# A change to a kernel

A Trainium2 kernel in raw Bass. Each change is traced through the code before it is run; then its result is given, and at the end why.

## The inputs

From the reference program:

~~~python
D_MODEL = 1024
BATCH = 1
SEQ = 256
DEPTH = 1
DEC_BATCH = 8
DEC_SEQ = 1
PAST_LEN = 2048
PAGE_SIZE = 128
N_META = 16
D_POOL = D_MODEL // 2
N_POOL_GROUPS = 4
POOL_GROUP = D_POOL // N_POOL_GROUPS
POOL_WINDOWS = (2, 4, 8, 16)
POOL_BUF = max(POOL_WINDOWS) - 1
D_CONV = D_MODEL // 2
CONV_WIDTH = 3
CONV_BUF = CONV_WIDTH - 1
D_IN_PROJ = D_POOL + 3 * D_CONV + 2 * D_MODEL
N_EXPERTS = 32
TOP_K = 4
D_FF = D_MODEL
SWIGLU_LIMIT = 7.0
SWIGLU_ALPHA = 1.702
MOE_BLOCK = 128
RMS_EPS = 1e-5
kernel_name = 'hybrid_pool_shortconv_moe_step'
_drawn_inputs = setup_inputs
def setup_inputs(seed: int = 0) -> dict:
    key = jax.random.key(seed)
    ks = jax.random.split(key, 24)
    n = jax.random.normal
    f32 = jnp.float32
    return {
        'x_prompt': n(ks[0], (BATCH, SEQ, D_MODEL), f32),
        'x_sample': n(ks[1], (DEC_BATCH, DEC_SEQ, D_MODEL), f32),
        'state_pool': n(ks[2], (DEPTH, DEC_BATCH, POOL_BUF, D_POOL), f32),
        'state_conv': n(ks[3], (DEPTH, DEC_BATCH, CONV_BUF, D_CONV), f32),
        'meta_tokens': n(ks[4], (N_META, D_MODEL), f32),
        'g_mix': 1.0 + 0.01 * n(ks[5], (DEPTH, D_MODEL), f32),
        'w_in': n(ks[6], (DEPTH, D_MODEL, D_IN_PROJ), f32) * D_MODEL ** -0.5,
        'w_pool_grp': n(ks[7], (DEPTH, N_POOL_GROUPS, POOL_GROUP, POOL_GROUP), f32) * POOL_GROUP ** -0.5,
        'pool_scale': 1.0 + 0.02 * n(ks[8], (DEPTH, D_POOL), f32),
        'w_pool_up': n(ks[9], (DEPTH, D_POOL, D_MODEL), f32) * D_POOL ** -0.5,
        'w_conv': n(ks[10], (DEPTH, CONV_WIDTH, D_CONV), f32) * CONV_WIDTH ** -0.5,
        'w_conv_out': n(ks[11], (DEPTH, D_CONV, D_MODEL), f32) * D_CONV ** -0.5,
        'w_o': n(ks[12], (DEPTH, D_MODEL, D_MODEL), f32) * D_MODEL ** -0.5,
        'g_ffn': 1.0 + 0.01 * n(ks[13], (DEPTH, D_MODEL), f32),
        'w_router': n(ks[14], (DEPTH, D_MODEL, N_EXPERTS), f32) * D_MODEL ** -0.5,
        'b_router': 0.01 * n(ks[15], (DEPTH, N_EXPERTS), f32),
        'w_gu': n(ks[16], (DEPTH, N_EXPERTS, D_MODEL, 2 * D_FF), f32) * D_MODEL ** -0.5,
        'b_gu': 0.01 * n(ks[17], (DEPTH, N_EXPERTS, 2 * D_FF), f32),
        'w_down': n(ks[18], (DEPTH, N_EXPERTS, D_FF, D_MODEL), f32) * D_FF ** -0.5,
        'b_down': 0.01 * n(ks[19], (DEPTH, N_EXPERTS, D_MODEL), f32),
        'g_final': 1.0 + 0.01 * n(ks[20], (D_MODEL,), f32),
    }
def setup_inputs(seed=0):
    import zlib
    import numpy as np
    out = dict(_drawn_inputs(seed))
    spreads = {}
    factors = {'b_gu': 8.0, 'b_down': 8.0, 'g_final': 5.868}
    for name, (base, spread) in spreads.items():
        noise = np.random.default_rng([zlib.crc32(name.encode()), seed]).standard_normal(out[name].shape)
        drawn = base * np.exp(spread * noise) if base else spread * noise
        out[name] = __import__('jax').numpy.asarray(drawn.astype(out[name].dtype))
    for name, factor in factors.items():
        out[name] = (out[name] * factor).astype(out[name].dtype)
    return out
~~~

## The kernel

This version passes the check below. Parts that the changes do not touch are left out, as marked.

~~~python
from contextlib import ExitStack
import concourse.bass as bass
from concourse import mybir
ALU = mybir.AluOpType
ACT = mybir.ActivationFunctionType
AXX = mybir.AxisListType.X
F32 = mybir.dt.float32
F32R = mybir.dt.float32r
BF16 = mybir.dt.bfloat16
I32 = mybir.dt.int32
U32 = mybir.dt.uint32
P = 128
D = 1024
KT = D // P
HALF = 512
CH = HALF // P
META, PROMPT, SAMPLE = 16, 256, 8
TOK = PROMPT + SAMPLE
COLS = META + TOK
NT = 3
WINDOWS = (2, 4, 8, 16)
PBUF, CBUF, CW = 15, 2, 3
E, TOPK = 32, 4
SLOTS = 64
ROUNDS = -(-TOK // SLOTS)
# ... lines 26 to 32 left out
WIN_SLOTS = 6
LAST_BANKS = (6, 0, 2)
BIAS_BANKS = (6, 0, 6)
NCHUNK = 32
# ... lines 37 to 48 left out
def build(nc, x_prompt, x_sample, state_pool, state_conv, meta_tokens, g_mix, w_in, w_pool_grp, pool_scale,
          w_pool_up, w_conv, w_conv_out, w_o, g_ffn, w_router, b_router, w_gu, b_gu, w_down, b_down, g_final,
          y_prompt, y_sample, new_pool_prompt, new_conv_prompt, new_pool_sample, new_conv_sample):
    with ExitStack() as ctx:
        def sb(name, shape, dt=F32):
            return ctx.enter_context(nc.sbuf_tensor(name, shape, dt))
        def sem(name):
            return ctx.enter_context(nc.semaphore(name))
        with nc.sbuf_tensor("win_low", [P, WIN_SLOTS, 2 * D], F32R) as win_low, \
                nc.sbuf_tensor("win_high", [P, 2, 2 * D], F32R) as win_high, \
                nc.sbuf_tensor("h_high", [P, KT, COLS], F32R) as h_high, \
                nc.sbuf_tensor("values", [P, 10880 - KT * COLS], F32), \
                nc.sbuf_tensor("cb_high", [P, CH, TOK], F32R) as cb_high, \
                nc.sbuf_tensor("pa_low", [P, CH, TOK], F32R) as pa_low, \
                nc.sbuf_tensor("cb_low", [P, CH, TOK], F32R) as cb_low, \
                nc.sbuf_tensor("between", [P, 14336 - 10880 - 3 * CH * TOK], F32), \
                nc.sbuf_tensor("pa_high", [P, CH, TOK], F32R) as pa_high, \
                nc.sbuf_tensor("end_of_ring", [P, 8 * 2 * D - 14336 - CH * TOK], F32), \
                nc.sbuf_tensor("h_low", [P, KT, COLS], F32R) as h_low, \
                nc.sbuf_tensor("rest_of_half", [P, CH * D - KT * COLS], F32), \
                nc.sbuf_tensor("pool_low", [P, CH, D], F32R) as pool_low:
            pass
        with nc.sbuf_tensor("first_slots", [P, 4, 2 * D], F32), \
                nc.sbuf_tensor("wo_high_1", [P, KT, HALF], F32R) as wo_high_1, \
                nc.sbuf_tensor("wo_low_1", [P, KT, HALF], F32R) as wo_low_1, \
                nc.sbuf_tensor("second_slots", [P, 7, 2 * D], F32), \
                nc.sbuf_tensor("m_low", [P, KT, PROMPT], F32R) as m_low, \
# ... lines 76 to 81 stand in the diff
        with nc.sbuf_tensor("m_high", [P, 7, HALF], F32R) as m_high:
            pass
        XP = sb("XP", [P, 7, D], BF16)
        work = sb("work", [P, 2112])
        table = sb("table", [P, E, 2 * NT])
        bias_gu = sb("bias_gu", [P, E, 2, CH, 2])
        ident = sb("ident", [P, P])
        slot_no = sb("slot_no", [P, 2 * SLOTS])
        pick = sb("pick", [P, NT, SLOTS], BF16)
        first_scale = sb("first_scale", [P, 1])
        pick_twice = sb("pick_twice", [P, NT, 2 * SLOTS])
        XgT = sb("XgT", [P, KT, SLOTS])
        with nc.sbuf_tensor("below", [P, P], F32) as below:
            pass
        with nc.sbuf_tensor("junk", [P, 2 * NT * P], BF16) as junk, \
                nc.sbuf_tensor("before_spread", [P, NT * P], F32) as before_spread:
            pass
        spread = sb("spread", [P, NT, P], F32R)
        spread_last = sb("spread_last", [P, NT, P], F32R)
        slot_gate = sb("slot_gate", [P, 1])
        slot_gate_last = sb("slot_gate_last", [P, 1])
        actT = sb("actT", [P, CH, 2, SLOTS])
        with nc.sbuf_tensor("rest_high", [P, HALF], F32) as rest_high, \
                nc.sbuf_tensor("rest_low", [P, HALF], F32) as rest_low:
            pass
        tail_rows = rest_high
        y_high = sb("y_high", [P, HALF], F32R)
        y_low = sb("y_low", [P, HALF], F32R)
        params = sb("params", [P, 32])
        cur = sb("cur", [P, NT])
        cur_back = sb("cur_back", [P, 2 * NT])
# ... lines 113 to 118 stand in the diff
        poolT = work[:, 0:480].rearrange("p (c b r) -> p c b r", c=CH, r=PBUF)
        convT = work[:, 480:544].rearrange("p (c b r) -> p c b r", c=CH, r=CBUF)
        tails = sb("tails", [P, CH, TAILS])
        u_cols, cv_cols = tails[:, :, 0:PBUF + SAMPLE], tails[:, :, PBUF + SAMPLE:TAILS]
        scr_a = work[:, 1568:1840]
        scr_b = work[:, 1840:2112]
        x2T = work[:, 0:KT * TOK].rearrange("p (k t) -> p k t", t=TOK)
        down_last = gu_ring[:, 0:4, :].rearrange("p s (k n) -> p (s k) n", k=2)
        down_beside = sb("down_beside", [P, 2, D])
        dealt_rows = [down_ring[:, 1, HALF * h:HALF * h + HALF] for h in range(2)]
        g_fin_all = gu_ring[:, 4, 0:D]
        low = gu_ring[:, KT:2 * KT, :].rearrange("p k n -> p (k n)")
        uT = low[:, 2240:3360].rearrange("p (k t) -> p k t", t=COLS)
        cT = low[:, 3360:4480].rearrange("p (k t) -> p k t", t=COLS)
        bT = low[:, 4480:5536].rearrange("p (k t) -> p k t", t=TOK)
        cvT = low[:, 5536:6656].rearrange("p (k t) -> p k t", t=COLS)
# ... lines 135 to 144 left out
        one_rows = [work[32 * h:32 * h + 1, D:D + P] for h in range(2)]
# ... lines 146 to 152 left out
        samp_stage = work[0:SAMPLE, 0:D]
# ... lines 154 to 171 left out
        pick_first = route(1, SLOTS)
# ... lines 173 to 222 left out
        h_rounded = sem("h_rounded")
        h_ready = sem("h_ready")
        win_rounded = sem("win_rounded")
        win_first = sem("win_first")
        win_ready = sem("win_ready")
        z_done = sem("z_done")
# ... lines 229 to 290 left out
        spread_turned = sem("spread_turned")
        spread_ready = sem("spread_ready")
# ... lines 293 to 303 left out
        gu_product = sem("gu_product")
        act_ready = sem("act_ready")
        high_ready = sem("high_ready")
        low_ready = sem("low_ready")
        scattered = sem("scattered")
        added = sem("added")
# ... lines 310 to 315 stand in the diff
        last_row_landed = sem("last_row_landed")
        block = ctx.enter_context(nc.Block())
        def h_pieces(h):
            return [h[:, 4 * q:4 * q + 4, META + P * t:META + P * t + P] for t in range(2) for q in range(2)] + \
                [h[:, :, COLS - SAMPLE:COLS], h[:, :, 0:META]]
        def turned_pieces():
# ... lines 322 to 334 left out
        def _(sp):
# ... lines 336 to 349 left out
            for b in range(NCHUNK // 2):
                if b >= WIN_SLOTS:
                    sp.wait_ge(z_done, 2 * (b - WIN_SLOTS) + 2)
# ... lines 353 to 366 left out
            sp.wait_ge(z_done, 28)
# ... lines 368 to 371 left out
            sp.wait_ge(z_done, 32)
# ... lines 373 to 514 left out
            def down_quarters(i, e, landed):
                for q in range(CH):
                    sp.wait_ge(down_used, 4 * i + (q - 3))
                    sp.dma_start(down_ring[:, 2 * q:2 * q + 2, :], down_rows(e, 2 * q, 2)).then_inc(landed[q], 16)
# ... lines 519 to 537 left out
        def _(pool):
            nc.gpsimd.memset(ident[:], 0.0).then_inc(consts, 1)
            nc.gpsimd.memset(below[:], 1.0).then_inc(consts, 1)
            nc.gpsimd.memset(table[:], -1.0).then_inc(consts, 1)
# ... lines 542 to 544 left out
            nc.gpsimd.memset(table[:, :, NT:2 * NT], 0.0).then_inc(consts, 1)
# ... lines 546 to 549 left out
            nc.gpsimd.tensor_copy(slot_no[:], scr_a.bitcast(I32)[:, 0:2 * SLOTS]).then_inc(consts, 1)
# ... lines 551 to 553 left out
            nc.gpsimd.tensor_copy(first_chunk(win_high[:, 0, :]), first_chunk(gu_ring[:, 0, :])).then_inc(win_first, 1)
            for k in range(KT):
                pool.wait_ge(m_rounded, k + 1)
                nc.gpsimd.tensor_tensor(out=m_low[:, k, :].rearrange("p (t n) -> p t n", t=2),
                                        in0=mT[:, k, :].rearrange("p (t n) -> p t n", t=2),
                                        in1=m_high_of(k).bitcast(F32), op=ALU.subtract).then_inc(m_split, 1)
        @block.scalar
        def _(act):
# ... lines 562 to 577 left out
            def round_half(half):
                act.wait_ge(win_landed[0], 16)
                nc.scalar.activation(by_chunk(win_high[:, 0, :], half), by_chunk(gu_ring[:, 0, :], half),
                                     ACT.Copy).then_inc(win_rounded, 1)
            def round_block(b):
                act.wait_ge(win_landed[b % WIN_SLOTS], 16 * (b // WIN_SLOTS + 1))
                if b >= 2:
                    act.wait_ge(z_done, 2 * (b - 2) + 2)
                nc.scalar.activation(win_high[:, b % 2, :], gu_ring[:, b % WIN_SLOTS, :],
                                     ACT.Copy).then_inc(win_rounded, 1)
            def round_up(half):
                act.wait_ge(up_landed, 16)
                nc.scalar.activation(pool_high[:, 2 * half:2 * half + 2, :], pool_up[:, 2 * half:2 * half + 2, :],
                                     ACT.Copy).then_inc(up_rounded, 1)
            def round_convout(half):
                act.wait_ge(convout_landed[half], 16)
                nc.scalar.activation(conv_high[:, half, :], conv_out[:, half, :], ACT.Copy).then_inc(convout_rounded, 1)
            def keep_z(n):
                if n < 12:
                    dst = (uT, cT[:, :, NEAR:COLS], bT)[n // 4]
                    act.wait_ge(z_done, n + 1)
                    nc.scalar.activation(dst[:, n % 4, :], PS[:, n % 4, 0:COLS - first_column(n)],
                                         ACT.Copy).then_inc(z_kept, 1)
                elif n >= 16:
                    act.wait_ge(z_done, n + 1)
                    nc.scalar.activation(gatesT[:, n - 16, :], PS[:, n % 4, 0:TOK], ACT.Sigmoid).then_inc(z_kept, 1)
            for n, (high, turned) in enumerate(zip(h_pieces(h_high), turned_pieces())):
                act.wait_ge(x_turned, min(n + 1, 5))
                nc.scalar.activation(high, turned, ACT.Copy).then_inc(h_rounded, 1)
# ... lines 607 to 611 left out
            for b in range(NCHUNK // 2):
# ... lines 613 to 618 left out
                if b == 12:
                    round_up(0)
                    act.wait_ge(pa_ready, 4)
                    nc.scalar.activation(pa_high[:], paT, ACT.Copy).then_inc(pa_rounded, 1)
                if b == 13:
                    round_up(1)
                    nc.scalar.activation(cb_high[:], cbT, ACT.Copy).then_inc(cb_rounded, 1)
                if b == 15:
                    round_convout(1)
                if b == 4:
                    act.dma_start(wr[:].rearrange("p (m r) e -> p m r e", r=CH),
                                  w_router[0].rearrange("(m p r) e -> p m r e", p=P, r=CH)).then_inc(late_landed, 16)
                    act.dma_start(br_all[:], b_router.to_broadcast([P, E])).then_inc(late_landed, 16)
# ... lines 632 to 634 left out
            def round_wo(h, j):
                act.wait_ge(wo_landed[h], 16)
                nc.scalar.activation(wo_high[h][:, 4 * j:4 * j + 4, :], wo_half[h][:, 4 * j:4 * j + 4, :],
                                     ACT.Copy).then_inc(wo_rounded, 1)
            def round_m(k):
                act.wait_ge(summed, k + 1)
                nc.scalar.activation(m_high_of(k), mT[:, k, :].rearrange("p (t n) -> p t n", t=2),
                                     ACT.Copy).then_inc(m_rounded, 1)
# ... lines 643 to 654 left out
            for q in range(4):
                nc.scalar.activation(samp_stage[:, 256 * q:256 * q + 256], PS[32 * q:32 * q + SAMPLE, 4, 0:256],
                                     ACT.Copy).then_inc(samp_staged, 1)
# ... lines 658 to 674 left out
            def part(n, t, h):
# ... lines 676 to 680 left out
            def next_part(n, t, h):
# ... lines 682 to 684 left out
                nc.scalar.activation(dst, rests[(t, h)][rows, :], ACT.Copy).then_inc(second_part, 1)
            def keep_turned(n, t, h):
                act.wait_ge(x2_turned, n + 1)
                if t < 2:
                    nc.scalar.activation(x2T[:, CH * h:CH * h + CH, P * t:P * t + P],
                                         PS[:, TURN_BANKS[t][h], :].rearrange("p (k t) -> p k t", k=CH),
                                         ACT.Copy).then_inc(x2_kept, 1)
                else:
                    nc.scalar.activation(x2T[:, :, 2 * P:TOK],
                                         PS[:, 4, 0:KT * SAMPLE].rearrange("p (k t) -> p k t", k=KT),
                                         ACT.Copy).then_inc(x2_kept, 1)
# ... lines 696 to 705 left out
            for h in range(2):
                part(h, 2, h)
# ... lines 708 to 711 left out
            part(2, 0, 0)
            part(3, 0, 1)
# ... lines 714 to 722 left out
            def deal(h):
                nc.scalar.activation(dealt_rows[h].rearrange("t (r p) -> t r p", r=CH),
                                     Y[:, 1, HALF * h:HALF * h + HALF].rearrange("t (p r) -> t r p", r=CH),
                                     ACT.Copy).then_inc(rows_dealt, 1)
# ... lines 727 to 734 left out
            for h in range(2):
                part(4 + h, 1, h)
            for h in range(2):
                act.wait_ge(first_rest, 5 + h)
                next_part(4 + h, 1, h)
            act.wait_ge(shifted, 1)
            nc.scalar.activation(ex, ex, ACT.Exp).then_inc(exped, 1)
            def back(i, way=spread, gate=slot_gate, bank=4):
                act.wait_ge(spread_turned, i + 1)
# ... lines 744 to 752 stand in the diff
                nc.scalar.activation(sig, hgu[:, 0:HALF], ACT.Sigmoid, scale=ALPHA).then_inc(sig_ready, 1)
            def keep_gate(i, first, before=0):
                if not first:
                    sigmoid(before)
                act.wait_ge(gu_used, 8 * i + 8)
                if not first:
                    act.wait_ge(act_ready, before + 1)
                nc.scalar.activation(hgu[:, 0:HALF], PS[:, 0, :], ACT.Copy).then_inc(gate_kept, 1)
                if not first:
                    back(before)
            def item(i, before):
                keep_gate(i, False, before)
                high(before)
            act.wait_ge(tails_turned, 1)
            act.wait_ge(third_part, 6)
            nc.scalar.activation(tail_rows[0:TAILS, :], PS[0:TAILS, 3, :], ACT.Copy).then_inc(tails_kept, 1)
# ... lines 769 to 777 left out
            for t in range(NT):
                cols = P if t < 2 else SAMPLE
                for h in range(2):
                    nc.scalar.activation(GT[t][h][:, 0:cols], PS[0:E, 4, P * t:P * t + cols], ACT.Copy).then_inc(gt_kept, 1)
            act.wait_ge(stored, 16 * 6)
            item(1, 0)
            act.wait_ge(more_ready, 1)
            more = act.value_load(more_sb[0:1, 0:1], min_val=0, max_val=ROUNDS - 1)
            with act.Fori(0, more * E + (E - 3)) as m:
# ... lines 787 to 803 stand in the diff
        @block.tensor
        def _(pe):
            mm = nc.tensor.matmul
            pe.wait_ge(dve, 1)
            for _ in range(6):
                mm(PS[:, 2, :], XP[:, 6, 0:P], XP[:, 6, 0:HALF], start=True, stop=True)
            pe.wait_ge(gmix_landed, 32)
            pe.wait_ge(dve, 3)
            for h in range(2):
                last = mm(PS[:, h, :], one_rows[h], g_mix_rows[h], start=True, stop=True)
            last.then_inc(gmix_spread, 1)
            pe.wait_ge(consts, 8)
            def warm(n):
                for _ in range(n):
                    mm(PS[:, 2, 0:P], ident[:], ident[:], start=True, stop=True)
            warm(WARM[0])
            for t in range(NT):
                pe.wait_ge(normed, 1 + t)
                rows = P if t < 2 else SAMPLE + META
                for k in range(KT):
                    out = PS[:, 4 + 2 * t + k // 4, P * (k % 4):P * (k % 4) + P] if t < 2 else \
                        PS[:, 3, rows * k:rows * k + rows]
                    last = nc.tensor.transpose(out, XN1[0:rows, t, P * k:P * k + P], ident[0:rows, 0:rows])
# ... lines 827 to 829 left out
            def turn_small_rows():
                pe.wait_ge(rows_landed, 144)
                nc.tensor.transpose(PS[:, 4, 8:24], param_rows, ident[0:16, 0:16])
                by_r = gffn_rows.rearrange("m (p r) -> m r p", r=CH)
                for q in range(CH):
                    last = nc.tensor.transpose(PS[:, 4, 24:32].rearrange("p (m r) -> p r m", r=CH)[:, q, :], by_r[:, q, :],
                                               ident[0:2, 0:2])
                last.then_inc(rows_turned, 1)
                for j in range(CH):
                    last = nc.tensor.transpose(PS[:, 5, P * j:P * j + P],
                                               bgu_rows.rearrange("e (p j) -> e j p", j=CH)[:, j, :], ident[:])
                last.then_inc(rows_turned, 1)
                n = SAMPLE * PBUF
                for c in range(CH):
                    last = nc.tensor.transpose(PS[:, 6, n * c:n * c + n], pool_rows[:, P * c:P * c + P], ident[0:n, 0:n])
                last.then_inc(rows_turned, 1)
                n = SAMPLE * CBUF
                for c in range(CH):
                    last = nc.tensor.transpose(PS[:, 7, n * c:n * c + n], conv_rows[:, P * c:P * c + P], ident[0:n, 0:n])
                last.then_inc(rows_turned, 1)
            for n in range(NCHUNK):
                lo = first_column(n)
                b = n // 2
                if n == 4:
                    turn_small_rows()
                if n >= 4:
                    z_evacuated(pe, n - 4)
                w_high, w_low = (part.rearrange("p (k n) -> p k n", k=KT)
                                 for part in (win_high[:, b % 2, :], win_low[:, b % WIN_SLOTS, :]))
                parts = ((w_high, h_high), (w_high, h_low), (w_low, h_high))
                def product(k, part, first, final):
                    w, h = parts[part]
                    return mm(PS[:, n % 4, 0:COLS - lo], w[:, k, P * (n % 2):P * (n % 2) + P], h[:, k, lo:COLS],
                              start=first, stop=final)
                if n < 2:
                    for part in range(3):
                        pe.wait_ge(*((win_rounded if n else win_first, 1), (h_ready, 6), (win_ready, n + 1))[part])
                        if part == 0:
                            pe.wait_ge(h_rounded, 6)
                        for k in range(KT):
                            last = product(k, part, k == 0 and part == 0, k == KT - 1 and part == 2)
                else:
                    pe.wait_ge(win_ready, b + 2)
                    for k in range(KT):
                        for part in range(3):
                            last = product(k, part, k == 0 and part == 0, k == KT - 1 and part == 2)
                last.then_inc(z_done, 1)
                if n == 23:
                    pe.wait_ge(rows_kept, 5)
                    pe.wait_ge(pm_ready, 4)
                    pe.wait_ge(grp_landed, 16)
                    for g in range(CH):
                        mm(PS[:, 4 + g, 0:TOK], grp[:, g, :], pmT[:, g, :], start=True, stop=True
                           ).then_inc(grp_done, 1)
            def branch(n, m, of, weights, values):
                parts = tuple(zip(weights, values))
                for k in range(CH):
                    for part, (w, x) in enumerate(parts):
                        last = mm(PS[:, 4 + n % 4, 0:TOK], of(w, k, m), x[:, k, :],
                                  start=(k == 0 and part == 0), stop=(k == CH - 1 and part == 2))
# ... lines 890 to 908 left out
            def out_highs(t, h, ks=range(KT)):
                for k in ks:
                    pe.wait_ge(wo_rounded, 2 * h + k // 4 + 1)
                    pe.wait_ge(m_rounded, k + 1)
                    mm(PS[:, 2 * t + h, :], m_high_of(k)[:, t, :], wo_high[h][:, k, :], start=(k == 0), stop=False)
                    pe.wait_ge(m_split, k + 1)
                    last = mm(PS[:, 2 * t + h, :], m_low[:, k, P * t:P * t + P], wo_high[h][:, k, :],
                              start=False, stop=False)
                return last
            def out_lows(t, h, ks=range(KT)):
                for k in ks:
                    pe.wait_ge(wo_split, 2 * h + k // 4 + 1)
                    last = mm(PS[:, 2 * t + h, :], m_high_of(k)[:, t, :], wo_low[h][:, k, :], start=False,
# ... lines 922 to 928 left out
            def turn_samples():
                for k in range(KT):
                    last = nc.tensor.transpose(PS[:, 4, SAMPLE * k:SAMPLE * k + SAMPLE], by_row(SAMPLE, 2, k),
                                               ident[0:SAMPLE, 0:SAMPLE])
                last.then_inc(x2_turned, 1)
            def turn_rows(t, h):
                for k in range(CH):
                    last = nc.tensor.transpose(PS[:, TURN_BANKS[t][h], P * k:P * k + P], by_row(P, t, CH * h + k),
                                               ident[:])
# ... lines 938 to 1025 left out
            for k in range(KT):
                pe.wait_ge(rows_dealt, k // CH + 1)
                last = mm(first_rows(k), dealt_rows[k // CH][:, P * (k % CH):P * (k % CH) + P], pick_first,
# ... lines 1029 to 1031 left out
            def turn_gates():
                pe.wait_ge(mask_ready, 4)
                for t in range(NT):
                    rows = P if t < 2 else SAMPLE
                    last = nc.tensor.transpose(PS[0:E, 4, P * t:P * t + rows], G[0:rows, t, :], ident[0:rows, 0:rows])
# ... lines 1037 to 1041 left out
            def scatter_part(t, way, part, first):
                for h in range(2):
                    rows = slice(SLOTS * h, SLOTS * h + SLOTS)
                    last = mm(PS[:, LAST_BANKS[t] + h, :], way[rows, t, :], part[rows, :], start=first, stop=not first)
                return last
            def scatter(t):
                halves = [(h, slice(SLOTS * h, SLOTS * h + SLOTS)) for h in range(2)]
                for h, rows in halves:
                    mm(PS[:, 6 + h, :], spread[rows, t, :], y_high[rows, :], start=True, stop=False)
                for h, rows in halves:
                    last = mm(PS[:, 6 + h, :], spread[rows, t, :], y_low[rows, :], start=False, stop=True)
                last.then_inc(scattered, 1)
            def bias_products(t):
                for h in range(2):
                    last = mm(PS[:, BIAS_BANKS[t] + h, :], GT[t][h],
# ... lines 1057 to 1063 left out
            def gate_up(i, u, landed, two_before, between=None):
                by_halves = type(i) is int and i == 0
                pe.wait_ge(*((first_half_ready, 1) if by_halves else (xg_ready, i + 1)))
                for k in range(KT):
                    if by_halves and k == CH:
                        pe.wait_ge(xg_ready, 1)
                    if between:
                        pe.wait_ge(last_rows[k], 16)
                    elif k % 2 == 0:
                        by_row = 16 if k == 0 and u == 0 and two_before is not None else 0
                        pe.wait_ge(gu_landed[CH * u + k // 2], landed + by_row)
                    w = gu_ring[:, KT * u + k, :]
                    for b in range(2):
                        for h in range(2):
                            last = mm(PS[SLOTS * h:SLOTS * h + SLOTS, b, :], XgT[:, k, :],
                                      w[:, D * b + HALF * h:D * b + HALF * h + HALF],
                                      start=(k == 0), stop=(k == KT - 1))
                    last.then_inc(gu_used, 1)
# ... lines 1082 to 1088 stand in the diff
                    nc.tensor.transpose(PS[:, bank, P * t:P * t + P], pick_twice[:, t, :], ident[:])
                for t in range(NT):
                    last = mm(PS[:, bank, NT * P:NT * P + 1], pick_twice[:, t, :], cur_back[:, NT + t:NT + t + 1],
                              start=(t == 0), stop=(t == NT - 1))
                last.then_inc(spread_turned, 1)
            def down(i, beside=False, quarters=None):
                pe.wait_ge(spread_ready, 2 * i + 2)
# ... lines 1096 to 1104 left out
            def down_row(f, weights, acts, bank):
                for h in range(2):
                    last = mm(PS[SLOTS * h:SLOTS * h + SLOTS, bank, :], acts[:, f % 4, f // 4, :],
# ... lines 1108 to 1110 left out
            def turn(i):
                pe.wait_ge(gate_kept, i + 1)
                by_j = hgu.rearrange("s (b p j) -> s b j p", b=2, j=CH)
                for j in range(CH):
                    last = nc.tensor.transpose(PS[:, 2, P * j:P * j + P], by_j[:, 0, j, :], ident[:])
                last.then_inc(gate_turned, 1)
                pe.wait_ge(up_kept, i + 1)
                for j in range(CH):
                    last = nc.tensor.transpose(PS[:, 3, P * j:P * j + P], by_j[:, 1, j, :], ident[:])
                last.then_inc(up_turned, 1)
            def item(i, u, landed, before=None, two_before=None, biases=False, quarters=None):
                gate_up(i, u, landed, two_before)
                if before is not None:
                    way_back(before)
# ... lines 1125 to 1136 left out
                if before is not None:
                    down(before, beside=(type(before) is int and before == 0), quarters=quarters)
                turn(i)
            gate_up(0, 0, 32, None)
# ... lines 1141 to 1149 left out
            more = pe.value_load(more_sb[0:1, 0:1], min_val=0, max_val=ROUNDS - 1)
            with pe.Fori(0, more * (E // 2) + (E // 2 - 2)) as pair:
                item(2 * pair + 2, 0, 16 * pair + 48, 2 * pair + 1, 2 * pair)
                item(2 * pair + 3, 1, 16 * pair + 48, 2 * pair + 2, 2 * pair + 1)
            def from_end(n):
                return more * E + (E - n)
# ... lines 1156 to 1163 stand in the diff
                    turn(last)
                if f % 2 == 0:
                    pe.wait_ge(before_landed[f // 2], 16)
                down_row(f, down_ring, actT[:], 4)
            pe.wait_ge(act_ready, last + 1)
            for f in range(KT):
# ... lines 1170 to 1174 left out
                if f in (1, 3, 5):
# ... lines 1176 to 1179 left out
                    scatter_part(t, spread_last, y_high, True)
                    scatter_part(t, spread_last, y_low, False).then_inc(scattered, 1)
            pe.wait_ge(high_ready, last + 1)
            for t in range(NT):
                pe.wait_ge(added, more * (3 * E) + (3 * (E - 2) + t + 2))
                scatter_part(t, spread, y_high, True)
            pe.wait_ge(low_ready, last + 1)
            for t in range(NT):
                scatter_part(t, spread, y_low, False).then_inc(scattered, 1)
        @block.vector
        def _(v):
            tt, ts, stt = nc.vector.tensor_tensor, nc.vector.tensor_scalar, nc.vector.scalar_tensor_tensor
            count = [0]
            def step(ins):
                count[0] += 1
                ins.then_inc(dve, 1)
                v.wait_ge(dve, count[0])
            def mark(ins):
                count[0] += 1
                ins.then_inc(dve, 1)
            def done():
                v.wait_ge(dve, count[0])
            mark(nc.vector.memset(XP[:, 6, :], 0.0))
            for h in range(2):
                mark(nc.vector.memset(one_rows[h], 1.0))
            mark(nc.vector.memset(stat[:], 1.0))
            mark(nc.vector.memset(eps[:], EPS))
# ... lines 1207 to 1218 left out
            done()
# ... lines 1220 to 1229 left out
            def low_half(half):
                v.wait_ge(win_rounded if half else win_first, 1)
                tt(by_chunk(win_low[:, 0, :], half), by_chunk(gu_ring[:, 0, :], half),
                   by_chunk(win_high[:, 0, :], half).bitcast(F32), ALU.subtract).then_inc(win_ready, 1)
            def low_block(b):
                v.wait_ge(win_rounded, b + 1)
                tt(win_low[:, b % WIN_SLOTS, :], gu_ring[:, b % WIN_SLOTS, :],
                   win_high[:, b % 2, :].bitcast(F32), ALU.subtract).then_inc(win_ready, 1)
            for n, (turned, high, rest) in enumerate(zip(turned_pieces(), h_pieces(h_high), h_pieces(h_low))):
                v.wait_ge(h_rounded, n + 1 if n < 4 else 6)
                tt(rest, turned, high.bitcast(F32), ALU.subtract).then_inc(h_ready, 1)
# ... lines 1241 to 1253 left out
            def pooling(g, w):
# ... lines 1255 to 1264 left out
                stt(pmT[:, g, PROMPT:TOK], scr_a[:, 0:SAMPLE], 1.0 / w, uT[:, g, end:COLS], ALU.mult,
                    ALU.subtract).then_inc(pm_ready, 1)
                v.wait_ge(pm_ready, g + 1)
            def gated_value(c):
                v.wait_ge(z_done, 13 + c)
                tt(cvT[:, c, NEAR:COLS], PS[:, c, 0:COLS - NEAR], cT[:, c, NEAR:COLS], ALU.mult).then_inc(cv_done, 1)
            def convolution(c):
# ... lines 1272 to 1281 left out
                tt(cbT[:, c, :], scr_a[:, 0:TOK], bT[:, c, :], ALU.mult).then_inc(cb_ready, 1)
                v.wait_ge(cb_ready, c + 1)
            for b in range(NCHUNK // 2):
# ... lines 1285 to 1296 left out
                if b == 7:
                    v.wait_ge(cv_done, 4)
                    nc.vector.tensor_copy(u_cols, uT[:, :, COLS - SAMPLE - PBUF:COLS]).then_inc(tails_aside, 1)
                    nc.vector.tensor_copy(cv_cols, cvT[:, :, COLS - SAMPLE - CBUF:COLS]).then_inc(tails_aside, 1)
# ... lines 1301 to 1308 left out
                if b == 13:
                    v.wait_ge(pa_rounded, 1)
                    tt(pa_low[:], paT, pa_high[:].bitcast(F32), ALU.subtract).then_inc(pa_split, 1)
                    up_rest(1)
                    v.wait_ge(cb_rounded, 1)
                    tt(cb_low[:], cbT, cb_high[:].bitcast(F32), ALU.subtract).then_inc(cb_split, 1)
            v.wait_ge(z_kept, 28)
            for m in range(KT):
                v.wait_ge(pooled, m + 1)
                tt(gatesT[:, m, :], PS[:, 4 + m % 4, 0:TOK], gatesT[:, m, :], ALU.mult).then_inc(gated, 1)
                if m in (1, 3):
                    convout_rest(m // 2)
            for m in range(KT):
# ... lines 1322 to 1324 left out
                tt(mT[:, m, :], gatesT[:, m, 0:PROMPT], scr_a[:, 0:PROMPT], ALU.add).then_inc(summed, 1)
                tt(mT_samp[:, m, :], gatesT[:, m, PROMPT:TOK], scr_a[:, PROMPT:TOK], ALU.add).then_inc(mixed, 1)
# ... lines 1327 to 1338 left out
            tt(wr[:], wr[:], g_ffn_cols.unsqueeze(2).to_broadcast([P, KT, E]), ALU.mult).then_inc(wr_ready, 1)
# ... lines 1340 to 1346 left out
            def residual(t, h):
                if t < 2:
                    v.wait_ge(wo_done, 2 * h + t + 2)
                    cols = slice(HALF * h, HALF * h + HALF)
                    tt(Y[:, t, cols], PS[:, 2 * t + h, :], Y[:, t, cols], ALU.add).then_inc(resid, 1)
                else:
                    v.wait_ge(samp_staged, 4)
                    tt(Y[0:SAMPLE, 2, :], samp_stage, Y[0:SAMPLE, 2, :], ALU.add).then_inc(resid, 1)
            def half_mean(n, t):
                rows = slice(0, P if t < 2 else SAMPLE)
                v.wait_ge(squared, NT + (1, 3, 4)[n])
                ts(stat[rows, 1, t:t + 1], stat[rows, 0, t:t + 1], 1.0 / D, EPS, ALU.mult, ALU.add).then_inc(meaned, 1)
# ... lines 1359 to 1370 left out
            def keep_third(n, t, h):
# ... lines 1372 to 1375 left out
                if t < 2:
                    tt(XP[:, 4 + t, cols], rests[(t, h)], XP[:, 2 + t, cols], ALU.subtract).then_inc(third_part, 1)
                else:
# ... lines 1379 to 1381 left out
                    tt(XP[PARTS_AT[2]:PARTS_AT[2] + SAMPLE, 6, cols], rests[(t, h)][rows, :], samp_second[:],
                       ALU.subtract).then_inc(third_part, 1)
# ... lines 1384 to 1439 left out
            tt(first_scale[:], mask_small[:, 1, 0:1], stat[:, 3, 1:2], ALU.mult).then_inc(scale_ready, 1)
            v.wait_ge(scale_ready, 1)
            v.wait_ge(ranks, 3)
            stt(pick_first, slot_no[:, 0:SLOTS], PS[:, RANK_BANKS[1], E:E + 1],
                first_scale[:].to_broadcast([P, SLOTS]), ALU.is_equal, ALU.mult).then_inc(pick_ready, 1)
            def keep_gathered(count):
                v.wait_ge(gathered, count)
                tt(XgT[:], PS[:, 5, :].rearrange("p (k s) -> p k s", k=KT),
                   g_ffn_cols.unsqueeze(2).to_broadcast([P, KT, SLOTS]), ALU.mult).then_inc(xg_ready, 1)
            tt(ex, logits[:, :, 0:E], sought[:, :, 0:1].to_broadcast([P, NT, E]), ALU.subtract).then_inc(shifted, 1)
            keep_rest(4, 1, 0)
            keep_rest(5, 1, 1)
            for h, (wait, signal) in enumerate(((first_gathered, first_half_ready), (gathered, xg_ready))):
                ks = slice(CH * h, CH * h + CH)
                v.wait_ge(wait, 1)
                tt(XgT[:, ks, :], PS[:, FIRST_BANKS[h], 0:CH * SLOTS].rearrange("p (k s) -> p k s", k=CH),
                   g_ffn_cols[:, ks].unsqueeze(2).to_broadcast([P, CH, SLOTS]), ALU.mult).then_inc(signal, 1)
# ... lines 1457 to 1462 left out
            def make_pick(i):
# ... lines 1464 to 1466 left out
                tt(pick[:], slot_no[:, 0:SLOTS].unsqueeze(1).to_broadcast([P, NT, SLOTS]),
                   cur[:].unsqueeze(2).to_broadcast([P, NT, SLOTS]), ALU.is_equal).then_inc(pick_ready, 1)
            def make_twice(i):
                nc.vector.tensor_copy(cur_back[:], of_expert(i)).then_inc(back_ready, 1)
                v.wait_ge(back_ready, 2 * i + 1)
                ts(of_expert(i)[:, 0:NT], cur_back[:, 0:NT], -1.0 * SLOTS, None, ALU.add).then_inc(back_ready, 1)
                v.wait_ge(back_ready, 2 * i + 2)
                tt(pick_twice[:], slot_no[:].unsqueeze(1).to_broadcast([P, NT, 2 * SLOTS]),
                   cur_back[:, 0:NT].unsqueeze(2).to_broadcast([P, NT, 2 * SLOTS]), ALU.is_equal
                   ).then_inc(twice_ready, 1)
# ... lines 1477 to 1484 left out
            tt(G, ex, exs.unsqueeze(2).to_broadcast([P, NT, E]), ALU.mult).then_inc(mask_ready, 1)
# ... lines 1486 to 1499 left out
            def add_rows(i, t, bank=6):
                rows = slice(0, P if t < 2 else SAMPLE)
                v.wait_ge(scattered, 3 * i + (t + 1))
                tt(Y[rows, t, :].rearrange("p (h n) -> p h n", h=2), PS[rows, bank:bank + 2, :],
                   Y[rows, t, :].rearrange("p (h n) -> p h n", h=2), ALU.add).then_inc(added, 1)
            def add_bias(t):
                rows = slice(0, P if t < 2 else SAMPLE)
                v.wait_ge(bias_done, t + 1)
                tt(Y[rows, t, :].rearrange("p (h n) -> p h n", h=2), PS[rows, BIAS_BANKS[t]:BIAS_BANKS[t] + 2, :],
                   Y[rows, t, :].rearrange("p (h n) -> p h n", h=2), ALU.add).then_inc(bias_added, 1)
            gate, up = hgu[:, 0:HALF], hgu[:, HALF:2 * HALF]
            def biased(b, e):
                bias = bias_gu[:, e, b, :, :].rearrange("p j h -> p (j h)") if type(e) is int else \
                    bias_gu[:, bass.ds(e, 1), b, :, :].rearrange("p a j h -> p (a j h)")
                tt(hgu[:, HALF * b:HALF * b + HALF].rearrange("p (c s) -> p c s", s=SLOTS),
                   PS[:, 2 + b, :].rearrange("p (c s) -> p c s", s=SLOTS),
                   bias.unsqueeze(2).to_broadcast([P, 8, SLOTS]), ALU.add).then_inc((g_biased, u_biased)[b], 1)
            def swiglu(i, e, acts=actT[:]):
# ... lines 1518 to 1521 left out
                ts(gate, gate, LIMIT, None, ALU.min).then_inc(g_ready, 1)
# ... lines 1523 to 1527 left out
                stt(up, up, 1.0, gate, ALU.add, ALU.mult).then_inc(gu_product, 1)
                v.wait_ge(gu_product, i + 1)
                v.wait_ge(sig_ready, i + 1)
                tt(acts.rearrange("p j h s -> p (j h s)"), up, sig, ALU.mult).then_inc(act_ready, 1)
            def low_part(i, gate=slot_gate, bank=4):
                v.wait_ge(high_ready, i + 1)
                stt(y_low[:], PS[:, bank, :], gate[:], y_high[:].bitcast(F32), ALU.mult,
                    ALU.subtract).then_inc(low_ready, 1)
            def keep_up(i, before=None):
                v.wait_ge(gu_used, 8 * i + 8)
                if before is not None:
                    v.wait_ge(act_ready, before + 1)
                nc.vector.tensor_copy(up, PS[:, 1, :]).then_inc(up_kept, 1)
            def item(i, after, before=None, e_before=0, two_before=None, biases=False):
                if before is not None:
                    swiglu(before, e_before)
                    make_twice(before)
                if two_before is not None:
                    for t in range(NT):
                        add_rows(two_before, t)
                if after is not None and (type(after) is not int or after > 1):
# ... lines 1549 to 1553 left out
                if after is not None:
                    keep_gathered(after + 1)
                if biases:
                    add_bias(2)
                if after is not None and before is not None:
                    low_part(before)
            item(0, 1)
            item(1, 2, 0, biases=True)
# ... lines 1562 to 1574 stand in the diff
            for t in range(NT):
                add_rows(before, t, LAST_BANKS[t])
            low_part(last, slot_gate, 5)
            for t in range(NT):
                add_rows(last, t, LAST_BANKS[t])
            v.wait_ge(gfin_landed, 16)
# ... lines 1581 to 1590 left out
_OUTS = [((1, PROMPT, D), 'float32'), ((SAMPLE, 1, D), 'float32'), ((1, 1, PBUF, HALF), 'float32'),
# ... lines 1592 to 1609 left out
~~~

## The check

Each version is built for the chip and then run in the instruction-level simulator with its race detector on. The run must end, and the outputs must be finite and agree with the reference within bounds. A version can fail by a data race, a semaphore race, a deadlock, NaN or inf, wrong values, a read of memory that it has not written, or a refusal by the build. The simulator fills memory that was never written with NaN and refuses most reads of bytes that still belong to an earlier tile. The race detector takes semaphore waits and drains, with what follows from them, as order. Queue order serves between TensorE's matmuls and transposes, except in the row-tile case below; on another engine it does not order a compute instruction's write after an earlier compute instruction's read, whatever the distance. It also counts as data races, when nothing orders them, two engines on one PSUM bank and 32-partition quadrant, reads included; two matmuls from different row tiles of one tiling mode into one bank and quadrant; and two Pool instructions in which different Q7 cores both read or both write the same 16 partitions, the cores being counted from each operand's start partition. A wait on an engine's compute instruction covers its earlier compute instructions. Most reads of SBUF or PSUM bytes last written under another tensor's name are refused, padding included.

## Change 1, to the kernel above

~~~diff
--- before.py
+++ after.py
@@ -76,6 +76,12 @@
                 nc.sbuf_tensor("wo_low_0", [P, KT, HALF], F32R) as wo_low_0, \
                 nc.sbuf_tensor("wo_high_0", [P, KT, HALF], F32R) as wo_high_0:
             pass
+        with nc.sbuf_tensor("until_late", [P, 7 * 2 * D + D], F32), \
+                nc.sbuf_tensor("late_picks", [P, 2, NT, P], BF16) as late_picks, \
+                nc.sbuf_tensor("late_columns", [P, 2, NT, P + 3], BF16) as late_columns, \
+                nc.sbuf_tensor("late_rests", [P, 2, 2, NT], F32) as late_rests, \
+                nc.sbuf_tensor("late_sums", [P, 2, NT], F32) as late_sums:
+            pass
         gu_ring = sb("gu_ring", [P, 2 * KT, 2 * D])
         down_ring = sb("down_ring", [P, KT, D])
         Y = sb("Y", [P, NT, D])
@@ -113,6 +119,8 @@
         stat = sb("stat", [P, 4, NT])
         more_sb = sb("more_sb", [P, 1], I32)
         PS = ctx.enter_context(nc.psum_tensor("PS", [P, 8, HALF], F32))
+        def late_block(bank):
+            return PS[:, bank, 0:NT * (P + 3)].rearrange("p (t n) -> p t n", n=P + 3)
         hgu = work[:, 0:1024]
         sig = work[:, 1024:1536]
         act_last = work[:, HALF:2 * HALF].rearrange("p (j h s) -> p j h s", j=CH, h=2)
@@ -310,6 +318,8 @@
         last_landed = [sem(f"last_landed{q}") for q in range(CH)]
         gfin_landed = sem("gfin_landed")
         fin = sem("fin")
+        late_picked = sem("late_picked")
+        late_gates = sem("late_gates")
         last_rows = [sem(f"last_rows{k}") for k in range(KT)]
         two_before_landed = [sem(f"two_before_landed{q}") for q in range(CH)]
         before_landed = [sem(f"before_landed{q}") for q in range(CH)]
@@ -744,9 +754,12 @@
                 nc.scalar.activation(way[:].rearrange("p t s -> p (t s)"), PS[:, bank, 0:NT * P],
                                      ACT.Copy).then_inc(spread_ready, 1)
                 nc.scalar.activation(gate[:], PS[:, bank, NT * P:NT * P + 1], ACT.Copy).then_inc(spread_ready, 1)
-            def high(i, gate=slot_gate, bank=4):
+            def late_back(i, way, bank):
+                act.wait_ge(spread_turned, i + 1)
+                nc.scalar.activation(way[:], late_block(bank)[:, :, 3:P + 3], ACT.Copy).then_inc(spread_ready, 1)
+            def high(i, gate=slot_gate, bank=4, kept=None):
                 act.wait_ge(down_used, 4 * i + 4)
-                act.wait_ge(spread_ready, 2 * i + 2)
+                act.wait_ge(spread_ready, kept if kept is not None else 2 * i + 2)
                 nc.scalar.activation(y_high[:], PS[:, bank, :], ACT.Copy, scale=gate[:]).then_inc(high_ready, 1)
             def sigmoid(i):
                 act.wait_ge(g_ready, i + 1)
@@ -787,17 +800,19 @@
                 item(m + 2, m + 1)
             last, before = more * E + (E - 1), more * E + (E - 2)
             sigmoid(before)
-            back(before, spread_last, slot_gate_last)
+            late_back(before, spread_last, 4)
             act.wait_ge(scattered, more * (3 * E) + 3 * (E - 2))
-            back(last, spread, slot_gate, 5)
+            late_back(last, spread, 5)
             act.wait_ge(gu_used, more * (8 * E) + 8 * E)
             act.wait_ge(act_ready, before + 1)
             nc.scalar.activation(hgu[:, 0:HALF], PS[:, 0, :], ACT.Copy).then_inc(gate_kept, 1)
             sigmoid(last)
             nc.scalar.preload_act_table(ACT.Sqrt)
-            high(before, slot_gate_last)
+            act.wait_ge(late_gates, 1)
+            high(before, slot_gate_last, kept=2 * before + 1)
             act.wait_ge(scattered, more * (3 * E) + 3 * (E - 1))
-            high(last, slot_gate, 5)
+            act.wait_ge(late_gates, 2)
+            high(last, slot_gate, 5, kept=2 * before + 2)
             for t in range(NT):
                 act.wait_ge(added, more * (3 * E) + (3 * (E - 1) + t + 2))
                 root(t, t, gu_ring[0:P if t < 2 else SAMPLE, 5 + t, 0:D])
@@ -1082,7 +1097,12 @@
                     if two_before is not None and k in (2, 4, 6):
                         scatter_item(two_before, k // 2 - 1)
                     if between and k in between:
-                        way_back(*between[k])
+                        late_way_back(*between[k])
+            def late_way_back(x, bank):
+                pe.wait_ge(late_picked, 1)
+                for t in range(NT):
+                    last = mm(late_block(bank)[:, t, :], late_picks[:, x, t, :], late_columns[:, x, t, :], start=True, stop=True)
+                last.then_inc(spread_turned, 1)
             def way_back(i, bank=4):
                 pe.wait_ge(twice_ready, i + 1)
                 for t in range(NT):
@@ -1156,8 +1176,9 @@
             last, before, two_before = from_end(1), from_end(2), from_end(3)
             landed = more * (8 * E) + (8 * E + 16)
             item(before, 0, landed, two_before, from_end(4), quarters=two_before_landed)
-            gate_up(last, 1, landed, two_before, between={3: (before,), 5: (last, 5)})
-            pe.wait_ge(spread_ready, 2 * last + 2)
+            gate_up(last, 1, landed, two_before, between={3: (0, 4), 5: (1, 5)})
+            pe.wait_ge(spread_ready, 2 * before + 2)
+            pe.wait_ge(late_gates, 2)
             pe.wait_ge(act_ready, before + 1)
             for f in range(KT):
                 if f == 2:
@@ -1562,13 +1583,29 @@
             with v.Fori(0, more * E + (E - 3)) as m:
                 item(m + 2, m + 3, m + 1, (m + 1) % E, m)
             last, before, two_before = more * E + (E - 1), more * E + (E - 2), more * E + (E - 3)
+            def pick_late():
+                gates = table[:, E - 2:E, NT:2 * NT]
+                mark(nc.vector.tensor_copy(late_columns[:, :, :, 0], gates))
+                for x in range(2):
+                    mark(tt(late_picks[:, x, :, :], slot_no[:].unsqueeze(1).to_broadcast([P, NT, 2 * SLOTS]),
+                            table[:, E - 2 + x, 0:NT].unsqueeze(2).to_broadcast([P, NT, 2 * SLOTS]), ALU.is_equal))
+                for x in range(2):
+                    mark(nc.vector.tensor_copy(late_columns[:, x, :, 3:P + 3], ident[:].unsqueeze(1).to_broadcast([P, NT, P])))
+                done()
+                step(tt(late_rests[:, 0, :, :], gates, late_columns[:, :, :, 0], ALU.subtract))
+                step(nc.vector.tensor_copy(late_columns[:, :, :, 1], late_rests[:, 0, :, :]))
+                step(tt(late_rests[:, 1, :, :], late_rests[:, 0, :, :], late_columns[:, :, :, 1], ALU.subtract))
+                nc.vector.tensor_copy(late_columns[:, :, :, 2], late_rests[:, 1, :, :]).then_inc(late_picked, 1)
+            def gate_late(x, i, gate, bank):
+                v.wait_ge(spread_turned, i + 1)
+                step(nc.vector.tensor_reduce(late_sums[:, x, :], late_block(bank)[:, :, 0:3], AXX, ALU.add))
+                nc.vector.tensor_reduce(gate[:], late_sums[:, x, :], AXX, ALU.add).then_inc(late_gates, 1)
+            pick_late()
             swiglu(before, E - 2)
-            make_twice(before)
-            add_rows(two_before, 0)
-            v.wait_ge(spread_turned, before + 1)
-            make_twice(last)
-            for t in range(1, NT):
+            for t in range(NT):
                 add_rows(two_before, t)
+            gate_late(0, before, slot_gate_last, 4)
+            gate_late(1, last, slot_gate, 5)
             keep_up(last, before)
             swiglu(last, E - 1, act_last)
             low_part(before, slot_gate_last)
~~~

### Trace

1. Hunks in order.
 - Overlay: `until_late`, `late_picks`, `late_columns`, `late_rests`, `late_sums`, in the bytes of `gu_ring`.
 - `late_block(bank)`: a view of 3 blocks of 131 fp32 in one PSUM bank.
 - Semaphores `late_picked` and `late_gates`.
 - Scalar: `late_back` reads columns 3:131 of the late block; `high` gets `kept`.
 - Scalar tail: `back` becomes `late_back` on banks 4 and 5, with added waits on `late_gates`.
 - Tensor: `late_way_back` does three bf16 matmuls in place of transposes plus gate products. `between` becomes `{3: (0, 4), 5: (1, 5)}`, and the wait before the down phase is restated.
 - Vector tail: `pick_late` and `gate_late` replace `make_twice(before)` and `make_twice(last)`, and the wait on `spread_turned` between them goes.

2. Space and placement. `until_late` spans 7*2048+1024 = 15360 floats, so the late tensors start in the second half of slot 7, 4096 bytes long. They need 1536 + 1572 + 48 + 24 = 3180 bytes. `down_last` is slots 0 to 3, `g_fin_all` is slot 4, and `root` uses `gu_ring[..., 5 + t, 0:D]`, which is only the first half of slot 7. The region is disjoint from them.

3. Can slot 7 still be in use when `pick_late` writes? Expert E-2 has u=0, so its row k=7 is slot 7; E-1 uses slots 8 to 15. `keep_up` waits `gu_used, 8 * i + 8`, which covers the last read of slot 7 for `before`. Its call inside the vector `item` must be in the left-out lines 1549 to 1553; the printed lines do not show it. The Tensor engine's read itself follows the landing of the load. No fault is shown.

4. First writes under the new names. `late_picks` is filled for x=0 and 1. `late_columns` gets column 0 for both x, columns 3:131 for both x, then columns 1 and 2. `late_rests[:, 0]` and `[:, 1]` precede their reads, with `done()` and `step` between dependent instructions. The last copy increments `late_picked`; a wait on it covers the earlier vector writes. Every byte the matmuls read is written under its own name.

5. Values. Output column 3+c of block t is the sum over tokens of pick[token, slot] * ident[token, c], hence the transposed pick. Columns 0 to 2 give three bf16 pieces of the gate; summing pieces and t gives the old gate. The table rows for E-2 and E-1 are read before any subtraction for that round, just as `cur_back` was taken before its subtraction. No later round needs that subtraction. The values agree.

6. Operand rules. A matmul of K=128, M=128, N=131 fits one bank; 3*131 = 393 fp32 is below 512. Both operands are bf16 and 262-byte steps keep 2-byte alignment. Each block is a single `start=True, stop=True` product, and `start` clears only the bits, so earlier blocks keep their data. The reductions write fp32 into [P, 3] and [P, 1]. All are legal.

7. Semaphore counts. Before the tail `spread_ready` is 2*before. Two `late_back` calls give 2*before+1 and 2*before+2, matching `kept` and the Tensor wait. `down(two_before)` needs 2*two_before+2 = 2*before, already met. `spread_turned` rises to before+1 and last+1. `late_gates` rises to 1 and 2. The removed `twice_ready` increments had only `way_back` as printed waiter, and it is not called in the tail now.

8. Deadlock? Tensor at k=3 needs `late_picked`, which Vector raises before `swiglu(before)`. Scalar needs `sigmoid(before)`, from `g_ready`. Vector's `gate_late` needs `spread_turned` and the scatters at k=2, 4, 6. None of these depends in print on a later `late_gates`. No cycle appears.

9. Bank reuse before the matmuls. Bank 4 was last read by `high(two_before)` and `low_part(two_before)`. The latter waits `high_ready` and precedes `pick_late` on Vector, so the `late_picked` wait orders both. Bank 5 was read by `keep_gathered`, whose `xg_ready` Tensor awaits before k=0. Both writes are ordered.

10. Who reads bank 4 after the matmuls? Scalar: `act.wait_ge(spread_turned, i + 1)`, then `activation(way[:], late_block(4)[:, :, 3:P + 3])`. Vector: `v.wait_ge(spread_turned, i + 1)`, then `tensor_reduce(late_sums[:, 0, :], late_block(4)[:, :, 0:3])`. The same increment releases both, and both cover all 128 partitions of one bank. In the old tail only Scalar read the turned bank, gate column included.

11. Does another chain order the two reads? Scalar to Vector: `late_back` raises only `spread_ready`, which no printed Vector line awaits. `swiglu(before)` awaits `sig_ready`, but `sigmoid(before)` comes ahead of `late_back`. `add_rows(two_before, t)` awaits `scattered`, up to 3*before. Those scatters run at k=2, 4, 6 of `gate_up(last)`, while Tensor awaits `spread_ready, 2 * before + 2` only after `gate_up`. The lines of `scatter_item` are left out, but it is the generic scatter of an earlier item, whose spread was kept before.
 Vector to Scalar: `gate_late` raises `late_gates` and `dve`; Scalar awaits `late_gates` only ahead of `high`, after both `late_back` calls. So neither direction is closed for bank 4.

12. Bank 5 likewise. Scalar's `late_back(last, spread, 5)` awaits `scattered` 3*before and `spread_turned` last+1. Vector's `gate_late(1, last, slot_gate, 5)` follows the same scatters and the same `spread_turned`. Again nothing lies between them. The timing is also close: both engines reach bank 5 soon after the k=6 scatter. The Trainium skill's PSUM page says a ScalarE read with a VectorE read in one bank and quadrant collides even on disjoint columns, so columns 0:3 against 3:131 gives no protection.

13. Remaining accesses. `slot_gate_last` is first written by Vector and read after `late_gates` 1. `slot_gate` was last read for two_before by `high` and by Vector's own `low_part`, both ahead of `gate_late(1)`. `down` into banks 4 and 5 follows `spread_ready` and `late_gates, 2`, so the new Vector reads are covered against Tensor.

14. Weighing. Values, space, names and counts hold as far as the lines show. The Scalar and Vector reads of bank 4, then bank 5, have no order on any schedule, and the detector counts reads against reads. The forecast is a PSUM bank conflict, first at bank 4 between `late_back(before, ...)` and `gate_late(0, ...)`.

Verdict before the run: it fails with a data race (chance of passing: 5 in 100).

### Result

The version failed with a data race.

~~~text
PsumBankConflict: PSUM bank conflict (core 0): DVE READ(PS) and the earlier Activation READ(PS) both use PSUM bank 4, partitions 0-31, and nothing orders them: the earlier instruction is Activation instruction #281 and engine DVE is only synchronized with Activation instructions through #280.
Prior Instruction I-1203 : ACT Activation wait:S[spread_turned]>=R[Activation_tmp_1198] out=[dt.float32r@spread_last_set:[[384, 128], [1, 384]]] in=[dt.float32@PS_set+2051:[[4096, 128], [131, 3], [1, 128]], 0, 1, 0] func=ActivationFunctionType.Copy  update:S[spread_ready]++1
Current Instruction I-4421 : DVE TensorReduce wait:S[spread_turned]>=R[DVE_tmp_4388] out=[dt.float32@late_sums_set:[[6, 128], [1, 3]]] in=[dt.float32@PS_set+2048:[[4096, 128], [131, 3], [1, 3]]] op=AluOpType.add axis=AxisListType.X  update:S[dve]++1
~~~

## Trying a fix

Steps 10 to 12 found this fault. In bank 4, partitions 0-31, DVE TensorReduce I-4421 of `gate_late(0, ...)` and Activation I-1203 (#281) of `late_back` wait only on `spread_turned`; DVE is synchronized through #280. Bank 5 repeats it. `gate_late` must await each copy's `spread_ready`.

~~~diff
--- before.py
+++ after.py
@@ -1599,4 +1599,5 @@
             def gate_late(x, i, gate, bank):
                 v.wait_ge(spread_turned, i + 1)
+                v.wait_ge(spread_ready, 2 * before + (x + 1))
                 step(nc.vector.tensor_reduce(late_sums[:, x, :], late_block(bank)[:, :, 0:3], AXX, ALU.add))
                 nc.vector.tensor_reduce(gate[:], late_sums[:, x, :], AXX, ALU.add).then_inc(late_gates, 1)
~~~

The first `late_back` raises `spread_ready` to `2 * before + 1` and the second to `2 * before + 2`, so each reduction now follows the Scalar read of its bank. No cycle appears: Scalar awaits `late_gates` only after both copies, and `swiglu(before)` and the `add_rows` calls precede the new waits. Tensor already awaits `late_gates`, 2 before the down phase. A fault hidden later in the tail remains possible but looks unlikely. Chance of passing: 88 in 100.

The patched version passed the check.

The run confirms that the added wait closes both reader pairs: the whole check passed, with no second fault in the tail. It was simulated, not run on a chip. The patch cures the fault. It gives up only the overlap of the two reads in each bank, which the rule forbids anyway; the split of the reading stays. The `spread_turned` wait kept in `gate_late` is now implied by the new one. The printed code shows no further place to mend.

## Why change 1 failed

The deciding rule, in the check's text and the Trainium skill's PSUM page, is that two engines on one bank and quadrant must be ordered, reads and disjoint columns included. The earlier kernel was safe because `back` on Scalar read both the turned picks and the gate column. The page reports status 1004 and wrong data when such reads overlap on trn2; whether they would overlap here was not run on a chip.

The trace in hindsight. The forecast before the run was right. Steps 10 and 11 decided it, and they hold.

Step 7 has a false statement. It says of `way_back` that "it is not called in the tail now". The Tensor tail's `item(before, 0, landed, two_before, ...)` still calls it for `two_before`. Its `twice_ready` value, two_before+1, comes from the Vector code before the tail, so the conclusion on counts stands.

Step 3 rested on left-out lines for the `keep_up` call, and step 11 on the unprinted `scatter_item`. The message settles the latter for bank 4: no chain reached the Scalar read.

Step 12's bank 5 conflict was not reached in the failing run. In the patched version x=1 awaits 2*before+2, which orders that pair, but no run tested bank 5 alone.

To carry over. When a change puts a second engine on a PSUM bank, such as a VectorE read beside a ScalarE read, check that any two accesses from different engines that share a 32-partition quadrant of it are ordered. A wait of one on the other's completion, or a chain of waits that leads there, is enough. A shared wait on the producing matmul does not order them, even when their columns are disjoint.
